# A change to a kernel

A Trainium2 kernel in Tile. Each change is traced through the code before it is run; then its result is given, and at the end why.

## The inputs

From the reference program:

~~~python
D_MODEL = 1024
BATCH = 1
SEQ = 256
DEPTH = 2
D_MIX = D_MODEL
D_ATTN = D_MIX // 2
D_POOL = D_MIX - D_ATTN
N_HEADS = 8
HEAD_DIM = D_ATTN // N_HEADS
ROT_DIM = HEAD_DIM // 4
ROPE_THETA = 500000.0
MOBA_BLOCK = 256
MOBA_TOPK = 3
Q_CHUNK = 32
POOL_WINDOWS = (2, 4, 8, 16)
N_POOL_GROUPS = len(POOL_WINDOWS)
POOL_GROUP = D_POOL // N_POOL_GROUPS
D_IN = 3 * D_ATTN + D_POOL
N_EXPERTS = 16
N_EXPERT_GROUPS = 4
EXPERTS_PER_GROUP = N_EXPERTS // N_EXPERT_GROUPS
TOP_K = 2
D_EXPERT = 512
DEEPNORM_ALPHA = (2 * DEPTH) ** 0.25
DEEPNORM_BETA = (8 * DEPTH) ** -0.25
N_MOD = 6
LN_EPS = 1e-5
NEG_INF = -1e30
kernel_name = "hymba_moba_pool_grouped_moe_deepnorm"
_drawn_inputs = setup_inputs
def setup_inputs(seed: int = 0) -> dict:
    key = jax.random.key(seed)
    ks = jax.random.split(key, 20)
    f32 = jnp.float32
    nrm = lambda k, shape, s: jax.random.normal(k, shape, f32) * s
    x = jax.random.normal(ks[0], (BATCH, SEQ, D_MODEL), f32)
    c = jax.random.normal(ks[1], (BATCH, D_MODEL), f32)
    w_mod = nrm(ks[2], (DEPTH, D_MODEL, N_MOD * D_MODEL), 0.5 * D_MODEL ** -0.5)
    b_mod = nrm(ks[3], (DEPTH, N_MOD * D_MODEL), 0.02)
    w_in = nrm(ks[4], (DEPTH, D_MODEL, D_IN), D_MODEL ** -0.5)
    col_scale = jnp.concatenate([jnp.ones((2 * D_ATTN,), f32),
                                 jnp.full((D_ATTN,), DEEPNORM_BETA, f32),
                                 jnp.ones((D_POOL,), f32)])
    w_in = w_in * col_scale
    w_pool = nrm(ks[5], (DEPTH, N_POOL_GROUPS, POOL_GROUP, POOL_GROUP), POOL_GROUP ** -0.5 * DEEPNORM_BETA)
    pool_scale = 1.0 + nrm(ks[6], (DEPTH, D_POOL), 0.1)
    w_out = nrm(ks[7], (DEPTH, D_MIX, D_MODEL), D_MIX ** -0.5 * DEEPNORM_BETA)
    ln1_g = 1.0 + nrm(ks[8], (DEPTH, D_MODEL), 0.05)
    ln1_b = nrm(ks[9], (DEPTH, D_MODEL), 0.02)
    w_router = nrm(ks[10], (D_MODEL, N_EXPERTS), D_MODEL ** -0.5)
    router_bias = nrm(ks[11], (N_EXPERTS,), 0.01)
    w_gate = nrm(ks[12], (DEPTH, N_EXPERTS, D_MODEL, D_EXPERT), D_MODEL ** -0.5)
    w_up = nrm(ks[13], (DEPTH, N_EXPERTS, D_MODEL, D_EXPERT), D_MODEL ** -0.5)
    w_down = nrm(ks[14], (DEPTH, N_EXPERTS, D_EXPERT, D_MODEL), D_EXPERT ** -0.5 * DEEPNORM_BETA)
    ln2_g = 1.0 + nrm(ks[15], (DEPTH, D_MODEL), 0.05)
    ln2_b = nrm(ks[16], (DEPTH, D_MODEL), 0.02)
    return {"x": x, "c": c, "w_mod": w_mod, "b_mod": b_mod, "w_in": w_in,
            "w_pool": w_pool, "pool_scale": pool_scale, "w_out": w_out,
            "ln1_g": ln1_g, "ln1_b": ln1_b, "w_router": w_router,
            "router_bias": router_bias, "w_gate": w_gate, "w_up": w_up,
            "w_down": w_down, "ln2_g": ln2_g, "ln2_b": ln2_b}
def setup_inputs(seed=0):
    import zlib
    import numpy as np
    out = dict(_drawn_inputs(seed))
    spreads = {}
    factors = {'b_mod': 3.182, 'pool_scale': 6.646}
    for name, (base, spread) in spreads.items():
        noise = np.random.default_rng([zlib.crc32(name.encode()), seed]).standard_normal(out[name].shape)
        drawn = base * np.exp(spread * noise) if base else spread * noise
        out[name] = __import__('jax').numpy.asarray(drawn.astype(out[name].dtype))
    for name, factor in factors.items():
        out[name] = (out[name] * factor).astype(out[name].dtype)
    return out
~~~

## The kernel

This version passes the check below. Parts that the changes do not touch are left out, as marked.

~~~python
import math
from contextlib import ExitStack
import concourse.bass as bass
import concourse.tile as tile
from concourse import mybir
from concourse._compat import with_exitstack
F = mybir.dt.float32
BF = mybir.dt.bfloat16
FR = mybir.dt.float32r
I32 = mybir.dt.int32
AF = mybir.ActivationFunctionType
OP = mybir.AluOpType
AX = mybir.AxisListType
D = 1024
S = 256
DEPTH = 2
# ... lines 17 to 21 left out
NPAIR = NE // 2
WINDOWS = (2, 4, 8, 16)
# ... lines 24 to 41 stand in the diff
                src()
                continue
            t = self.pool.tile([128, 2048], F, name="wr")
            v = t.rearrange("p (a b) -> p a b", a=src.shape[1])
# ... lines 46 to 51 stand in the diff
        del self.tiles[key]
        self.live -= 1
        self.pump()
@with_exitstack
def tile_trunk(ctx, tc, x, c, w_mod, b_mod, w_in, w_pool, pool_scale, w_out, ln1_g, ln1_b,
               w_router, router_bias, w_gate, w_up, w_down, ln2_g, ln2_b, rope_t, out):
# ... lines 58 to 67 stand in the diff
    psp = ctx.enter_context(tc.tile_pool(name="psp", bufs=8, space=bass.MemoryType.PSUM))
# ... lines 69 to 89 stand in the diff
    def add_pair(l, i):
        for nm, w in (("g", w_gate), ("u", w_up), ("d", w_down)):
            for q in range(2):
                for e in (2 * i, 2 * i + 1):
                    src = w[l, e].rearrange("(p k) n -> p k n", p=128)
                    k = src.shape[1] // 2
                    st.add((nm, l, e, q), src[:, q * k:(q + 1) * k, :])
    xt = big.tile([128, 2, D], F, name="xt")
    wps = {}
    def load_wp(l):
        wps[l] = const.tile([128, 4, 128], F, name="wp", bufs=1)
        nc.sync.dma_start(wps[l], w_pool[l].rearrange("g c e -> c g e"))
    add_mod(0, 1)
    st.add("x", lambda: nc.sync.dma_start(xt, x[0].rearrange("(t p) d -> p t d", p=128)))
# ... lines 104 to 114 stand in the diff
        for i in range(NPAIR):
            add_pair(l, i)
    cc = const.tile([128, 8], F, name="cc")
    nc.sync.dma_start(cc, c.rearrange("a (p k) -> (a p) k", k=8))
    st.pump()
    condT = const.tile([128, 8, 32], F, name="condT")
    P.memset(condT, 0.0)
    th = tiny.tile([128, 8], F, name="th")
    A.activation(th, cc, AF.Tanh, scale=0.5)
# ... lines 124 to 130 stand in the diff
    P.memset(zt[0:32], 0.0)
    for j, a in enumerate(norms):
        A.dma_start(zt[4 * j:4 * j + 4], a.rearrange("l (n d) -> (l n) d", n=2))
    for j, v in enumerate((2, 5)):
        A.dma_start(zt[16 + 4 * j:20 + 4 * j], b_mod[:, v * D:(v + 1) * D].rearrange("l (n d) -> l n d", n=2))
    psrow = const.tile([8, 128], F, name="psrow")
    A.dma_start(psrow, pool_scale.rearrange("l (g p) -> (l g) p", p=128))
    cs = const.tile([128, 2, 16], F, name="cs")
    A.dma_start(cs, rope_t)
    wr = const.tile([128, 8, 32], F, name="wr_")
    P.memset(wr, 0.0)
    A.dma_start(wr[:, :, 0:NE], w_router.rearrange("(p k) e -> p k e", k=8))
    rb = const.tile([128, NE], F, name="rb")
    A.dma_start(rb, bass.AP(tensor=router_bias.tensor, offset=router_bias.offset, ap=[[0, 128], [1, NE]]))
    jp = const.tile([128, 128], I32, name="jp")
    P.iota(jp, pattern=[[1, 128]], base=0, channel_multiplier=-1)
    ident = const.tile([128, 128], F, name="ident")
    V.tensor_scalar(ident, jp, 0.0, None, op0=OP.is_equal)
# ... lines 149 to 151 left out
    V.tensor_scalar(mask, jp, 0.0, NEG, op0=OP.is_gt, op1=OP.mult)
    tri = const.tile([128, 128], BF, name="tri")
    V.tensor_scalar(tri, jp, 0.0, None, op0=OP.is_gt)
# ... lines 155 to 158 left out
    slots = const.tile([128, 128], F, name="slots")
    P.iota(slots, pattern=[[1, 128]], base=-int(OFF), channel_multiplier=0, allow_small_or_imprecise_dtypes=True)
    selm = const.tile([128, 2], F, name="selm")
    V.tensor_add(selm, ident[:, 0:64:32], ident[:, 64:128:32])
    sel16 = const.tile([128, 32], F, name="sel16")
    V.reduce_sum(sel16, ident.rearrange("p (j e) -> p e j", e=32), axis=AX.X)
    before = const.tile([128, 4, 4], F, name="before")
# ... lines 166 to 172 left out
    P.iota(rcnt, pattern=[[0, 4], [1, 16]], base=1, channel_multiplier=0, allow_small_or_imprecise_dtypes=True)
    for g, w in enumerate(WINDOWS):
        V.tensor_scalar(rcnt[:, g], rcnt[:, g], float(w), None, op0=OP.min)
    V.reciprocal(rcnt, rcnt)
    pscol = const.tile([128, 8], F, name="pscol")
# ... lines 178 to 184 stand in the diff
        b = ps()
        bv = b[:, 0:256].rearrange("p (m k r) -> p m k r", m=2, k=8)
        for k in range(8):
# ... lines 188 to 193 stand in the diff
        T.matmul(z[0:96], id3[0:32], zt[0:32], start=True, stop=True)
        zr, zb = s2(), s2p.tile([128, 512], BF, name="s2")
        P.memset(rowz, 0.0)
        V.tensor_copy(zb[0:96], z[0:96])
        V.tensor_copy(rowz[0:32], zb[0:32])
        V.tensor_sub(zr[0:96], z[0:96], zb[0:96])
        V.tensor_copy(zb[0:96], zr[0:96])
        V.tensor_copy(rowz[32:64], zb[32:64])
        V.tensor_sub(zr[0:96], zr[0:96], zb[0:96])
        V.tensor_copy(rowz[64:96], zr[64:96])
        V.tensor_add(selz, ident[:, 0:32], ident[:, 32:64])
        V.tensor_add(selz, selz, ident[:, 64:96])
    colt = {}
    gb = {}
    macc = {}
    def mod_mm(l, v):
        acc = ps()
        for q in range(4):
            w = st.get(("m", l, v, q))
            for kk in range(2):
                for n in range(2):
                    j = 2 * kk + n
                    T.matmul(acc[32 * j:32 * j + 32, :], condT[:, 2 * q + kk, :], w[:, kk, n * 512:(n + 1) * 512],
                             start=(q == 0), stop=(q == 3))
            st.free(("m", l, v, q))
        macc[l, v] = acc
    def mod_fin(l, v):
        acc = macc.pop((l, v))
        part = prt.tile([128, 512], F, name="part")
        V.tensor_copy(part, acc)
        if v == 5:
            spread(l, v, [(selm[:, n:n + 1], part) for n in range(2)])
            return
        b = ps()
        for k in range(4):
            T.transpose(b[:, k * 128:(k + 1) * 128], part[:, k * 128:(k + 1) * 128], ident)
        col = const.tile([128, 8], F, name=f"col{v}", bufs=2)
        V.reduce_sum(col.rearrange("p (n k) -> p n k", n=2),
                     b.rearrange("p (k o n r) -> p n k o r", k=4, o=2, n=2)[:, :, :, :, 0], axis=AX.X)
        V.scalar_tensor_tensor(col, col, 1.0 if v == 1 else 0.0, bcol[:, 0, :, 6 * l + v], op0=OP.add, op1=OP.add)
        colt[l, v] = col
    def spread(l, v, parts):
        t = big.tile([128, D], F, name="gb")
        for n, (sel, src) in enumerate(parts):
            b = ps()
            r = 16 + 4 * (2, 5).index(v) + 2 * l + n
            T.matmul(b, sel.to_broadcast([128, 128]), src, start=True, stop=False)
# ... lines 241 to 249 stand in the diff
                k = 2 * q + kk
                if k == 0:
                    V.tensor_scalar(acc, w[:, kk], condT[:, k, 0:1], None, op0=OP.mult)
# ... lines 253 to 261 stand in the diff
        col = const.tile([128, 8], F, name=f"col{v}", bufs=2)
        for h in range(2):
            b = ps()
            for k in range(4):
                T.transpose(b[:, k * 128:(k + 1) * 128], acc[:, 4 * h + k::8], ident)
            V.reduce_sum(col[:, 4 * h:4 * h + 4], b.rearrange("p (k r) -> p k r", k=4), axis=AX.X)
        V.scalar_tensor_tensor(col, col, 1.0 if v == 4 else 0.0, bcol[:, 1, :, 6 * l + v], op0=OP.add, op1=OP.add)
        colt[l, v] = col
    def stats(src):
        b = tiny.tile([128, 2, 6], F, name="bn")
        for h in range(2):
            V.bn_stats(b[:, h, :], src[:, h * 512:(h + 1) * 512])
        return stats_end(b)
    def stats_end(b):
        mv = tiny.tile([128, 2], F, name="mv")
        V.bn_aggr(mv, b)
        rs = tiny.tile([128, 1], F, name="rs")
        V.tensor_scalar_add(rs, mv[:, 1:2], EPS)
        P.tensor_tensor(rs, rs, mhalf, op=OP.pow)
        return mv, rs
    def plain(dst, src):
        mv, rs = stats(src)
        V.tensor_scalar(dst, src, mv[:, 0:1], rs, op0=OP.subtract, op1=OP.mult)
    def affine(dst, src, tmp, G, B, st_=None):
        mv, rs = st_ or stats(src)
# ... lines 287 to 355 stand in the diff
                for cq in range(4):
                    T.transpose(b[:, cq * 128:(cq + 1) * 128], qk[:, t, n * 512 + cq * 128:n * 512 + (cq + 1) * 128], ident)
                (A.copy if n else V.tensor_copy)(dst[:, :, t * 128:(t + 1) * 128], b.rearrange("p (c s) -> p c s", c=4))
        b0 = [ps(), ps()]
        for cq in range(4):
            for o in range(2):
                T.matmul(b0[o][:, cq * 128:(cq + 1) * 128], qT[64 * o:64 * o + 64, cq, 0:128],
                         kT[64 * o:64 * o + 64, cq, 0:128], start=True, stop=True)
        b1 = [[ps(), ps()] for _ in range(2)]
        for cq in range(4):
            for o in range(2):
# ... lines 367 to 379 stand in the diff
            for o in range(2):
                v = bk[o].rearrange("p (c s) -> p c s", c=nh)
                V.tensor_add(v[:, :, n - 128:n], v[:, :, n - 128:n], mask[:, None, :].to_broadcast([128, nh, 128]))
                V.tensor_reduce(nm[:, o, 0:nh], v, axis=AX.X, op=OP.max, negate=True)
                for c_ in range(nh):
                    A.activation(Pt[:, c_, o], v[:, c_], AF.Exp, bias=nm[:, o, c_:c_ + 1], accum_out=sm[:, c_, o:o + 1])
            return sm
# ... lines 387 to 412 stand in the diff
            for hh in range(4):
                T.transpose(b[:, hh * 128:(hh + 1) * 128], P0h[:, 4 * j + hh], ident)
            A.copy(T0[:, 4 * j:4 * j + 4], b.rearrange("p (h s) -> p h s", h=4))
        b = ps()
        for cq in range(4):
            for o in range(2):
                h = 2 * cq + o
                T.matmul(b[64 * o:64 * o + 64, cq * 128:(cq + 1) * 128], vt[:, 0, h * 64:(h + 1) * 64], T0[:, h],
# ... lines 421 to 427 stand in the diff
                for q in (2, 3, 0, 1):
                    w = st.get(("out", l, q))
                    for kk in range(2):
                        k = 2 * q + kk
                        T.matmul(py[t][n], catT[:, k, t * 128:(t + 1) * 128], w[:, kk, n * 512:(n + 1) * 512],
                                 start=(q == 2 and kk == 0), stop=(q == 1 and kk == 1))
# ... lines 434 to 439 stand in the diff
            for j in range(2):
                b = ps()
                for hh in range(4):
                    T.transpose(b[:, hh * 128:(hh + 1) * 128], Ph[:, hh, j * 128:(j + 1) * 128], ident)
                A.copy(T1[j], b.rearrange("p (h s) -> p h s", h=4))
            b = ps()
            for c2 in range(2):
                for j in range(2):
                    for o in range(2):
                        hh = 2 * c2 + o
                        h = 4 * hf + hh
# ... lines 451 to 482 stand in the diff
        for k in range(8):
            j = k % 4
            T.matmul(bb[32 * j:32 * j + 32, 0:1], wr[:, k, :], sh2[:, k:k + 1], start=(k < 4), stop=(k >= 4))
        rbias = const.tile([128, 1], F, name="rbias", bufs=1)
        A.copy(rbias, bb[:, 0:1])
        turn(0)
        mod_mm(l, 5)
        norms_of(1)
        turn(1)
# ... lines 492 to 507 stand in the diff
            x1, x2 = r[:, :, 0:8], r[:, :, 8:16]
            co = cs[:, t:t + 1, 0:8].to_broadcast([128, 16, 8])
            si = cs[:, t:t + 1, 8:16].to_broadcast([128, 16, 8])
            tm = s2().rearrange("p (a h d) -> p a h d", a=4, d=8)
            V.tensor_mul(tm[:, 0], x1, co)
            V.tensor_mul(tm[:, 1], x2, si)
            V.tensor_mul(tm[:, 2], x2, co)
# ... lines 515 to 532 stand in the diff
    def pool_out(l, res, catT):
        wp = wps[l]
        for g2 in range(2):
            b = ps()
            for i in range(2):
                g = 2 * g2 + i
                T.matmul(b[:, i * 256:(i + 1) * 256], wp[:, g, :], res[g], start=True, stop=True)
            for i in range(2):
# ... lines 541 to 551 stand in the diff
            return tiny.tile([128] + shape, dt, name=name, bufs=1)
        mx = tn([2], "r_mx")
        sm = tn([2], "r_sm")
        V.tensor_reduce(mx, lg, axis=AX.X, op=OP.max, negate=True)
# ... lines 556 to 561 stand in the diff
        V.tensor_mul(sv, ex, sm[:, :, None].to_broadcast([128, 2, 16]))
        V.tensor_add(sv, sv, rb[:, None, :].to_broadcast([128, 2, 16]))
        gt = tn([8, 4, 4], "r_gt")
        eq = tn([8, 4, 4], "r_eq")
        si = se[:, :, :, None].to_broadcast([128, 8, 4, 4])
        sj = se[:, :, None, :].to_broadcast([128, 8, 4, 4])
        V.tensor_tensor(gt, sj, si, op=OP.is_gt)
        V.tensor_tensor(eq, sj, si, op=OP.is_equal)
        V.tensor_mul(eq, eq, before[:, None, :, :].to_broadcast([128, 8, 4, 4]))
        V.tensor_add(gt, gt, eq)
        rk = tn([8, 4], "r_rk")
        V.reduce_sum(rk, gt, axis=AX.X)
        tp = tn([8, 4], "r_tp")
        V.scalar_tensor_tensor(tp, rk, 1.5, se, op0=OP.is_lt, op1=OP.mult)
# ... lines 576 to 578 left out
        V.reduce_max(gm, gs, axis=AX.X)
# ... lines 580 to 582 left out
        V.reduce_max(gm, fg, axis=AX.X)
# ... lines 584 to 597 left out
        V.scalar_tensor_tensor(posm, M, -OFF, pos, op0=OP.mult, op1=OP.add)
        if l + 1 < DEPTH:
            mod_mm(l + 1, 0)
        def rest():
# ... lines 602 to 605 left out
            V.tensor_scalar(mx, mx, 0.5, None, op0=OP.mult)
            V.tensor_mul(gates, gates, mx[:, :, None].to_broadcast([128, 2, 16]))
            cnt = tiny.tile([128, 17], I32, name="r_cnt", bufs=1)
            V.tensor_copy(cnt[:, 0:16], pc[:, 0:16])
            V.reduce_max(cnt[:, 16:17], pc[:, 0:16], axis=AX.X)
            return gates, cnt
# ... lines 612 to 618 stand in the diff
            Sx = s2p.tile([128, 2, 4, 64], FR, name="s2")
            V.tensor_tensor(Sx, slots[:, None, None, 0:64].to_broadcast([128, 2, 4, 64]),
                            posm[:, :, e0:e0 + 4, None].to_broadcast([128, 2, 4, 64]), op=OP.is_equal)
# ... lines 622 to 628 stand in the diff
                    n = 0
                    for t in range(2):
                        for xs in (xh, xl):
                            T.matmul(b[:, k * 256:(k + 1) * 256], xs[:, t, 2 * h + k::8],
                                     Sx[:, t].rearrange("p e s -> p (e s)"), start=(n == 0), stop=(n == 3))
# ... lines 634 to 640 stand in the diff
                    else:
                        A.activation(o, b[:, k * 256:(k + 1) * 256], AF.Identity, scale=sc2[:, kk:kk + 1],
                                     bias=sh2[:, kk:kk + 1])
            XE[i] = XE[i + 1] = xe
        def scatter(i):
            e0 = 2 * i
            Sg = s2().rearrange("p (t e s) -> p t e s", t=2, e=4)
            V.tensor_mul(Sg, SX[i].bitcast(F), gates[:, :, e0:e0 + 4, None].to_broadcast([128, 2, 4, 64]))
            for j in range(2):
                b = ps()
                for t in range(2):
                    T.transpose(b[:, t * 128:(t + 1) * 128], Sg[:, t, 2 * j:2 * j + 2].rearrange("p e s -> p (e s)"), ident)
                so = s1p.tile([128, S], FR, name="sT", bufs=3)
                V.tensor_scalar(so, b[:, 0:S], 0.0, None, op0=OP.is_gt)
                gc = tiny.tile([128, 1], F, name="gc", bufs=3)
                V.reduce_sum(gc, b[:, 0:S], axis=AX.X)
                STt[i + j], GC[i + j] = so, gc
        def gate_up(i):
            bs = {}
            for nm in ("g", "u"):
                bs[nm] = ps()
                for q in range(2):
# ... lines 663 to 673 stand in the diff
            a = s2()
            V.tensor_mul(a, th, bs["u"])
            ACT[i] = a
        def act_t(i):
            b = ps()
            for k in range(4):
                T.transpose(b[:, k * 128:(k + 1) * 128], ACT[i][:, k::4], ident)
            a = s2().rearrange("p (k s) -> p k s", k=4)
# ... lines 682 to 688 stand in the diff
                    k = 2 * q + kk
                    for n in range(2):
                        for j in range(2):
                            T.matmul(bo[n][64 * j:64 * j + 64, :], AT[i][:, k, 64 * j:64 * j + 64],
                                     st.get(("d", l, 2 * i + j, q))[:, kk, n * 512:(n + 1) * 512],
# ... lines 694 to 707 stand in the diff
                for n in range(2):
                    c0 = slice(n * 512, (n + 1) * 512)
                    b = ps()
# ... lines 711 to 729 stand in the diff
                onehot(i + 1)
                gather(i + 1)
                act_t(i)
                scatter(i + 1)
            else:
# ... lines 735 to 741 stand in the diff
            Sx = s2p.tile([128, 2, 128], FR, name="s2")
            V.tensor_tensor(Sx[:, :, 0:n], slots[:, None, 0:n].to_broadcast([128, 2, n]),
                            pe[:, :, None].to_broadcast([128, 2, n]), op=OP.is_equal)
            Sg = s2(256).rearrange("p (t s) -> p t s", t=2)
            V.tensor_mul(Sg[:, :, 0:n], Sx[:, :, 0:n].bitcast(F), gates[:, :, e, None].to_broadcast([128, 2, n]))
            xe = xo.rearrange("p (k s) -> p k s", k=8)
            for h in range(2):
                b = ps()
                for k in range(4):
                    m = 0
                    for t in range(2):
                        for xs in (xh, xl):
# ... lines 754 to 756 left out
                for k in range(4):
                    kk = 4 * h + k
                    V.tensor_scalar(xe[:, kk, 0:n], b[:, k * 128:k * 128 + n], sc2[:, kk:kk + 1], sh2[:, kk:kk + 1],
# ... lines 760 to 765 left out
            bs = []
            for w in (w_gate, w_up):
                acc = ps()
# ... lines 769 to 785 left out
            bo = [ps(), ps()]
            for k in range(4):
                t_ = (w0, w1)[k % 2]
                P.dma_start(t_, w_down[l, e].rearrange("(p k) n -> p k n", p=128)[:, k, :])
                for m in range(2):
                    T.matmul(bo[m][0:n, :], aT[:, k, 0:n], t_[:, m * 512:(m + 1) * 512], start=(k == 0), stop=(k == 3))
            o = xo
            for m in range(2):
                V.tensor_mul(o[0:n, m * 512:(m + 1) * 512], bo[m][0:n], g2[0:n, m * 512:(m + 1) * 512])
            for t in range(2):
                for m in range(2):
                    b = ps()
                    T.matmul(b, sg[0:n, t * 128:(t + 1) * 128], o[0:n, m * 512:(m + 1) * 512], start=True, stop=True)
                    V.tensor_add(xt[:, t, m * 512:(m + 1) * 512], xt[:, t, m * 512:(m + 1) * 512], b)
        most = nc.values_load(cnt[0:1, 16:17], min_val=0, max_val=S)
        with tc.If(most > CAP):
            for e in range(NE):
                ce = nc.values_load(cnt[0:1, e:e + 1], min_val=0, max_val=S)
                with tc.If(ce > CAP):
                    over(e, CAP, 128)
                    with tc.If(ce > CAP + 128):
# ... lines 807 to 823 stand in the diff
    import numpy as np
    inv = np.float32(500000.0) ** (-(np.arange(8, dtype=np.float32) * np.float32(2.0) / np.float32(16)))
    ang = np.arange(S, dtype=np.float32)[:, None] * inv[None, :].astype(np.float32)
    t = np.concatenate([np.cos(ang), np.sin(ang)], axis=1).astype(np.float32)
    return np.ascontiguousarray(t.reshape(2, 128, 16).transpose(1, 0, 2))
def kernel(**inputs):
# ... lines 830 to 838 left out
    for name in _INS + ["rope"]:
        a = _np.ascontiguousarray(inputs[name])
        arrays[f"in_{name}_dram"] = a
        args.append(nc.dram_tensor(f"in_{name}_dram", a.shape, _mybir.dt.from_np(a.dtype), kind="ExternalInput").ap())
    args.append(nc.dram_tensor("out_0_dram", (1, S, D), _mybir.dt.float32, kind="ExternalOutput").ap())
# ... lines 844 to 847 left out
~~~

## The check

Each version is built for the chip and then run in the instruction-level simulator with its race detector on. The run must end, and the outputs must be finite and agree with the reference within bounds. A version can fail by a data race, a semaphore race, a deadlock, NaN or inf, wrong values, a read of memory that it has not written, or a refusal by the build. The simulator fills memory that was never written with NaN and refuses most reads of bytes that still belong to an earlier tile. Tile gives a tile its slot at its first write; tiles of one tag take their slots in the order in which the code first writes them, while other ready work may be reordered; a deadlock over slots is found when the kernel is built.

## Change 1, to the kernel above

~~~diff
--- before.py
+++ after.py
@@ -24,18 +24,18 @@
 ALPHA = (2 * DEPTH) ** 0.25
 EPS = 1e-5
 NEG = -1e30
-RING = 14
+NS = 18
 OFF = 1000.0
 class Stream:
-    def __init__(self, nc, pool, slots):
-        self.nc, self.pool, self.slots = nc, pool, slots
+    def __init__(self, nc, pool, limit):
+        self.nc, self.pool, self.limit = nc, pool, limit
         self.items, self.tiles = [], {}
         self.issued = 0
         self.live = 0
     def add(self, key, src):
         self.items.append((key, src))
     def pump(self):
-        while self.issued < len(self.items) and self.live < self.slots:
+        while self.issued < len(self.items) and self.live < self.limit:
             key, src = self.items[self.issued]
             self.issued += 1
             if callable(src):
@@ -46,6 +46,9 @@
             self.nc.sync.dma_start(v, src)
             self.tiles[key] = v
             self.live += 1
+    def allow(self, limit):
+        self.limit = limit
+        self.pump()
     def get(self, key):
         return self.tiles[key]
     def free(self, key):
@@ -58,10 +61,9 @@
     nc = tc.nc
     V, A, P, T = nc.vector, nc.scalar, nc.gpsimd, nc.tensor
     const = ctx.enter_context(tc.tile_pool(name="const", bufs=1))
-    ring = ctx.enter_context(tc.tile_pool(name="ring", bufs=RING))
+    ring = ctx.enter_context(tc.tile_pool(name="ring", bufs=NS))
     big = ctx.enter_context(tc.tile_pool(name="big", bufs=1))
-    s4p = ctx.enter_context(tc.tile_pool(name="s4p", bufs=8))
-    s2p = ctx.enter_context(tc.tile_pool(name="s2p", bufs=6))
+    s2p = ctx.enter_context(tc.tile_pool(name="s2p", bufs=7))
     prt = ctx.enter_context(tc.tile_pool(name="prt", bufs=1))
     s1p = ctx.enter_context(tc.tile_pool(name="s1p", bufs=3))
     tiny = ctx.enter_context(tc.tile_pool(name="tiny", bufs=2))
@@ -69,21 +71,22 @@
     ctx.enter_context(tc.manual_schedule())
     def ps():
         return psp.tile([128, 512], F, name="ps")
-    def s4(n=1024):
-        t = s4p.tile([128, 1088], F, name="s4")
-        return t[:, :n]
+    def slot(dt=F):
+        return ring.tile([128, 2048], dt, name="wr")
     def s2(n=512):
         return s2p.tile([128, 512], F, name="s2")[:, :n]
-    st = Stream(nc, ring, RING)
+    st = Stream(nc, ring, NS - 1)
     def add_mod(l, v):
         for q in range(4):
             st.add(("m", l, v, q), w_mod[l].rearrange("(p k) n -> p k n", k=8)
                    [:, 2 * q:2 * q + 2, v * D:(v + 1) * D])
     def add_in(l):
-        for h in range(2):
-            for q in range(4):
-                st.add(("in", l, h, q), w_in[l].rearrange("(k p) n -> p k n", p=128)
-                       [:, 2 * q:2 * q + 2, h * D:(h + 1) * D])
+        w = w_in[l].rearrange("(k p) n -> p k n", p=128)
+        for q in range(4):
+            st.add(("in", l, "qk", q), w[:, 2 * q:2 * q + 2, 0:D])
+        for i, nm in ((3, "p"), (2, "v")):
+            for q in range(2):
+                st.add(("in", l, nm, q), w[:, 4 * q:4 * q + 4, i * 512:(i + 1) * 512])
     def add_out(l):
         for q in (2, 3, 0, 1):
             st.add(("out", l, q), w_out[l].rearrange("(k p) n -> p k n", p=128)[:, 2 * q:2 * q + 2, :])
@@ -104,11 +107,11 @@
     add_mod(0, 0)
     for l in range(DEPTH):
         add_in(l)
-        add_mod(l, 2)
         st.add(("wp", l), lambda l=l: load_wp(l))
+        for v in (2, 4, 3):
+            add_mod(l, v)
         add_out(l)
-        for v in (4, 3, 5):
-            add_mod(l, v)
+        add_mod(l, 5)
         if l + 1 < DEPTH:
             add_mod(l + 1, 1)
             add_mod(l + 1, 0)
@@ -124,7 +127,7 @@
     V.tensor_scalar(th, th, 0.5, 0.5, op0=OP.mult, op1=OP.add)
     V.tensor_mul(condT[:, :, 0], th, cc)
     NV = DEPTH * 6
-    brow = s4p.tile([128, 1088], F, name="s4")[:, 0:D]
+    brow = slot()[:, 0:D]
     A.dma_start(brow[0:NV], b_mod.rearrange("l (v d) -> (l v) d", d=D))
     norms = (ln1_g, ln1_b, ln2_g, ln2_b)
     zt = prt.tile([128, 512], F, name="part")
@@ -178,7 +181,7 @@
     bcol = const.tile([128, 2, 8, 16], F, name="bcol")
     rowz = const.tile([128, 512], BF, name="rowz")
     selz = const.tile([128, 32], BF, name="selz")
-    def late_consts():
+    def bias_cols():
         t_ = ps()
         T.transpose(t_[:, 0:8], psrow, ident[0:8, 0:8])
         A.copy(pscol, t_[:, 0:8])
@@ -188,6 +191,7 @@
             T.transpose(bv[:, 0, k, 0:NV], brow[0:NV, k * 128:(k + 1) * 128], ident[0:NV, 0:NV])
             T.transpose(bv[:, 1, k, 0:NV], brow[0:NV, k::8], ident[0:NV, 0:NV])
         A.copy(bcol[:, :, :, 0:NV], bv[:, :, :, 0:NV])
+    def row_parts():
         z = ps()
         id3 = s2(96)
         V.tensor_copy(id3[0:32].rearrange("p (g r) -> p g r", g=3), ident[0:32, None, 0:32].to_broadcast([32, 3, 32]))
@@ -241,9 +245,7 @@
             T.matmul(b, selz[:, r:r + 1].to_broadcast([128, 128]), rowz, start=False, stop=True)
             A.copy(t[:, n * 512:(n + 1) * 512], b)
         gb[l, v] = t
-    vacc = {}
-    def mod_dve(l, v):
-        acc = s4()
+    def mod_dve(l, v, acc):
         for q in range(4):
             w = st.get(("m", l, v, q))
             for kk in range(2):
@@ -253,9 +255,7 @@
                 else:
                     V.scalar_tensor_tensor(acc, w[:, kk], condT[:, k, 0:1], acc, op0=OP.mult, op1=OP.add)
             st.free(("m", l, v, q))
-        vacc[l, v] = acc
-    def mod_dve_fin(l, v):
-        acc = vacc.pop((l, v))
+    def mod_dve_fin(l, v, acc):
         if v == 2:
             spread(l, v, [(onesf, acc[:, n * 512:(n + 1) * 512]) for n in range(2)])
             return
@@ -287,69 +287,78 @@
         V.scalar_tensor_tensor(tmp, src, mv[:, 0:1], G, op0=OP.subtract, op1=OP.mult)
         V.scalar_tensor_tensor(dst, tmp, rs, B, op0=OP.mult, op1=OP.add)
     def norm_rows(l, j):
-        ts = []
-        for a in (j, j + 1):
-            t = s4()
+        w = slot()
+        ts = [w[:, 0:D], w[:, D:2 * D]]
+        for i, t in enumerate(ts):
             for n in range(2):
-                r = 4 * a + 2 * l + n
+                r = 4 * (j + i) + 2 * l + n
                 b = ps()
                 T.matmul(b, selz[:, r:r + 1].to_broadcast([128, 128]), rowz, start=True, stop=True)
                 A.copy(t[:, n * 512:(n + 1) * 512], b)
-            ts.append(t)
         return ts
-    def mixer(l):
-        hT = big.tile([128, 8, S], F, name="hT")
-        xn = big.tile([128, 2, D], F, name="xn")
+    def enter(l, t, hT, xn):
+        plain(xn[:, t], xt[:, t])
+        for h in range(2):
+            b = ps()
+            for k in range(4):
+                kk = 4 * h + k
+                T.transpose(b[:, k * 128:(k + 1) * 128], xn[:, t, kk * 128:(kk + 1) * 128], ident)
+            for k in range(4):
+                kk = 4 * h + k
+                o, i = hT[:, kk, t * 128:(t + 1) * 128], b[:, k * 128:(k + 1) * 128]
+                if h and t:
+                    V.tensor_scalar(o, i, colt[l, 1][:, kk:kk + 1], colt[l, 0][:, kk:kk + 1], op0=OP.mult, op1=OP.add)
+                else:
+                    A.activation(o, i, AF.Identity, scale=colt[l, 1][:, kk:kk + 1], bias=colt[l, 0][:, kk:kk + 1])
+    def mixer(l, hT, xn, ready):
+        pq = [[ps(), ps()] for _ in range(2)]
         for t in range(2):
-            plain(xn[:, t], xt[:, t])
-        if l == 0:
-            mod_fin(0, 0)
-        for k2 in range(4):
-            b = ps()
-            for k in range(2):
-                for t in range(2):
-                    kk = 2 * k2 + k
-                    T.transpose(b[:, k * 256 + t * 128:k * 256 + t * 128 + 128], xn[:, t, kk * 128:(kk + 1) * 128], ident)
-            for k in range(2):
-                kk = 2 * k2 + k
-                if k2 % 2:
-                    V.tensor_scalar(hT[:, kk, :], b[:, k * 256:(k + 1) * 256], colt[l, 1][:, kk:kk + 1],
-                                    colt[l, 0][:, kk:kk + 1], op0=OP.mult, op1=OP.add)
-                else:
-                    A.activation(hT[:, kk, :], b[:, k * 256:(k + 1) * 256], AF.Identity,
-                                 scale=colt[l, 1][:, kk:kk + 1], bias=colt[l, 0][:, kk:kk + 1])
-        qk = big.tile([128, 2, D], F, name="xn")
-        pq = [[ps(), ps()] for _ in range(2)]
-        for q in range(4):
-            w = st.get(("in", l, 0, q))
-            for kk in range(2):
-                for t in range(2):
+            ready(t)
+            for q in range(4):
+                w = st.get(("in", l, "qk", q))
+                for kk in range(2):
                     for n in range(2):
                         k = 2 * q + kk
                         T.matmul(pq[t][n], hT[:, k, t * 128:(t + 1) * 128], w[:, kk, n * 512:(n + 1) * 512],
                                  start=(k == 0), stop=(k == 7))
-            st.free(("in", l, 0, q))
+                if t:
+                    st.free(("in", l, "qk", q))
+        acc2 = slot()
+        acc = {2: acc2[:, 0:D], 4: acc2[:, D:2 * D]}
+        mod_dve(l, 2, acc[2])
+        acc3 = slot()
+        acc[3] = acc3[:, 0:D]
+        if l:
+            mod_dve(l, 4, acc[4])
+            mod_dve(l, 3, acc[3])
+        qk = big.tile([128, 2, D], F, name="xn")
         for t in range(2):
             A.activation(qk[:, t, 0:512], pq[t][0], AF.Copy, scale=DH ** -0.5)
-            V.tensor_copy(qk[:, t, 512:1024], pq[t][1])
-        mod_dve(l, 2)
+            A.copy(qk[:, t, 512:1024], pq[t][1])
         rope(qk)
+        if not l:
+            mod_dve(l, 4, acc[4])
         pp = [ps(), ps()]
-        for q in range(4):
-            w = st.get(("in", l, 1, q))
-            for kk in range(2):
-                k = 2 * q + kk
+        for q in range(2):
+            w = st.get(("in", l, "p", q))
+            for kk in range(4):
+                k = 4 * q + kk
                 for g in range(4):
-                    T.matmul(pp[g // 2][:, (g % 2) * 256:(g % 2) * 256 + 256],
-                             w[:, kk, 512 + g * 128:512 + (g + 1) * 128], hT[:, k, :],
+                    T.matmul(pp[g // 2][:, (g % 2) * 256:(g % 2) * 256 + 256], w[:, kk, g * 128:(g + 1) * 128], hT[:, k, :],
                              start=(k == 0 and g % 2 == 0), stop=(k == 7), skip_group_check=True)
-        pz = s4(1088).rearrange("p (g s) -> p g s", g=4)
+            st.free(("in", l, "p", q))
+        zw = slot()
+        pz = zw[:, 0:1088].rearrange("p (g s) -> p g s", g=4)
+        SB = zw[:, 1088:1904].rearrange("p (g s) -> p g s", g=3)
+        SA = slot()[:, 0:1088].rearrange("p (g s) -> p g s", g=4)
         P.memset(pz[:, :, 0:16], 0.0)
         for t in range(2):
             A.copy(pz[:, 2 * t:2 * t + 2, 16:272], pp[t].rearrange("p (g s) -> p g s", g=2))
-        pr = pool(pz)
-        kT = s4().rearrange("p (c s) -> p c s", c=4)
-        qT = s4().rearrange("p (c s) -> p c s", c=4)
+        pr = pool(pz, SA, SB)
+        w = slot()
+        qT = w[:, 0:D].rearrange("p (c s) -> p c s", c=4)
+        kT = w[:, D:2 * D].rearrange("p (c s) -> p c s", c=4)
+        T0 = w[:, 0:D].rearrange("p (h s) -> p h s", h=8)
         for t in range(2):
             for n, dst in ((0, qT), (1, kT)):
                 b = ps()
@@ -367,13 +376,13 @@
                 T.matmul(b1[cq // 2][o][:, (cq % 2) * 256:(cq % 2) * 256 + 256], qT[64 * o:64 * o + 64, cq, 128:256],
                          kT[64 * o:64 * o + 64, cq, :], start=True, stop=True)
         pv = [ps(), ps()]
-        for q in range(4):
-            w = st.get(("in", l, 1, q))
-            for kk in range(2):
-                k = 2 * q + kk
+        for q in range(2):
+            w = st.get(("in", l, "v", q))
+            for kk in range(4):
+                k = 4 * q + kk
                 for t in range(2):
-                    T.matmul(pv[t], hT[:, k, t * 128:(t + 1) * 128], w[:, kk, 0:512], start=(k == 0), stop=(k == 7))
-            st.free(("in", l, 1, q))
+                    T.matmul(pv[t], hT[:, k, t * 128:(t + 1) * 128], w[:, kk, :], start=(k == 0), stop=(k == 7))
+            st.free(("in", l, "v", q))
         def softmax(Pt, bk, n, nh):
             nm = tiny.tile([128, 2, 4], F, name="nm", bufs=3)
             sm = tiny.tile([128, 4, 2], F, name="sm", bufs=3)
@@ -387,26 +396,21 @@
         def normal(eng, Pt, sm, n, nh):
             V.reciprocal(sm[:, 0:nh], sm[:, 0:nh])
             eng.tensor_mul(Pt, Pt, sm[:, 0:nh, :, None].to_broadcast([128, nh, 2, n]))
-        P0 = s4().rearrange("p (c o s) -> p c o s", c=4, o=2)
+        w = slot()
+        vt = w[:, 0:D].rearrange("p (t d) -> p t d", t=2)
+        P0 = w[:, D:2 * D].rearrange("p (c o s) -> p c o s", c=4, o=2)
         sm0 = softmax(P0, b0, 128, 4)
         normal(V, P0, sm0, 128, 4)
-        P1 = []
+        w = slot()
+        P1 = [w[:, hf * D:(hf + 1) * D].rearrange("p (c o s) -> p c o s", c=2, o=2) for hf in range(2)]
         for hf in range(2):
-            P1.append(s4().rearrange("p (c o s) -> p c o s", c=2, o=2))
             sm1 = softmax(P1[hf], b1[hf], 256, 2)
             normal(V, P1[hf], sm1, 256, 2)
-        vt = s4().rearrange("p (t d) -> p t d", t=2)
         for t in range(2):
             A.copy(vt[:, t], pv[t])
-        mod_dve_fin(l, 2)
-        g1 = gb[l, 2]
-        for q in (2, 3, 0, 1):
-            w = st.get(("out", l, q))
-            P.tensor_mul(w, w, g1[:, None, :].to_broadcast([128, 2, D]))
-        for v in (4, 3):
-            mod_dve(l, v)
+        if not l:
+            mod_dve(l, 3, acc[3])
         catT = big.tile([128, 8, S], F, name="hT")
-        T0 = s4().rearrange("p (h s) -> p h s", h=8)
         P0h = P0.rearrange("p c o s -> p (c o) s")
         for j in range(2):
             b = ps()
@@ -421,7 +425,6 @@
                          start=True, stop=True, skip_group_check=True)
         A.copy(catT[:, 0:4, 0:128], b.rearrange("p (c s) -> p c s", c=4))
         pool_out(l, pr, catT)
-        G, B = norm_rows(l, 0)
         py = [[ps(), ps()] for _ in range(2)]
         def out_mm(t):
             for n in range(2):
@@ -434,6 +437,7 @@
                     if t == 1 and n == 1:
                         st.free(("out", l, q))
         out_mm(0)
+        mod_dve_fin(l, 2, acc[2])
         for hf in range(2):
             T1 = [s2().rearrange("p (h s) -> p h s", h=4) for _ in range(2)]
             Ph = P1[hf].rearrange("p c o s -> p (c o) s")
@@ -451,32 +455,32 @@
                         T.matmul(b[64 * o:64 * o + 64, c2 * 128:(c2 + 1) * 128], vt[:, j, h * 64:(h + 1) * 64], T1[j][:, hh],
                                  start=(j == 0), stop=(j == 1), skip_group_check=True)
             A.copy(catT[:, 2 * hf:2 * hf + 2, 128:256], b[:, 0:256].rearrange("p (c s) -> p c s", c=2))
-        mod_dve_fin(l, 4)
-        mod_dve_fin(l, 3)
-        sc2, sh2 = colt[l, 4], colt[l, 3]
+        mod_dve_fin(l, 4, acc[4])
+        mod_dve_fin(l, 3, acc[3])
+        st.allow(NS - 4)
+        G, B = norm_rows(l, 0)
+        sc2, sh2, g1 = colt[l, 4], colt[l, 3], gb[l, 2]
         wrp = const.tile([128, 8, 32], F, name="wrp", bufs=1)
         P.tensor_mul(wrp, wr, sc2[:, :, None].to_broadcast([128, 8, 32]))
-        nh_ = big.tile([128, 2, D], FR, name="xn")
-        xnT = [s4().rearrange("p (k s) -> p k s", k=4) for _ in range(2)]
-        xn2 = []
+        w = slot()
+        xn2 = [w[:, t * D:(t + 1) * D] for t in range(2)]
+        xnT = slot().rearrange("p (k s) -> p k s", k=8)
         def norms_of(t):
-            s_ = s4()
+            z = xn2[t]
             bn = tiny.tile([128, 2, 6], F, name="bn")
             for n in range(2):
                 c0 = slice(n * 512, (n + 1) * 512)
-                V.scalar_tensor_tensor(s_[:, c0], xt[:, t, c0], ALPHA, py[t][n], op0=OP.mult, op1=OP.add)
-                V.bn_stats(bn[:, n, :], s_[:, c0])
-            affine(xt[:, t], s_, s_, G, B, stats_end(bn))
-            z = s4()
+                V.tensor_mul(z[:, c0], py[t][n], g1[:, c0])
+                V.scalar_tensor_tensor(z[:, c0], xt[:, t, c0], ALPHA, z[:, c0], op0=OP.mult, op1=OP.add)
+                V.bn_stats(bn[:, n, :], z[:, c0])
+            affine(xt[:, t], z, z, G, B, stats_end(bn))
             plain(z, xt[:, t])
-            xn2.append(z)
-            P.tensor_scalar(xt[:, t], xt[:, t], ALPHA, None, op0=OP.mult)
         def turn(t):
             for h in range(2):
                 b = ps()
                 for k in range(4):
                     T.transpose(b[:, k * 128:(k + 1) * 128], xn2[t][:, 4 * h + k::8], ident)
-                A.copy(xnT[h][:, :, t * 128:(t + 1) * 128], b.rearrange("p (k s) -> p k s", k=4))
+                A.copy(xnT[:, 4 * h:4 * h + 4, t * 128:(t + 1) * 128], b.rearrange("p (k s) -> p k s", k=4))
         out_mm(1)
         norms_of(0)
         bb = ps()
@@ -492,16 +496,17 @@
         bl = ps()
         for k in range(8):
             j = k % 4
-            T.matmul(bl[32 * j:32 * j + 32, 0:S], wrp[:, k, :], xnT[k // 4][:, k % 4, :], start=(k < 4), stop=(k >= 4))
+            T.matmul(bl[32 * j:32 * j + 32, 0:S], wrp[:, k, :], xnT[:, k, :], start=(k < 4), stop=(k >= 4))
         rpart = s2(S)
         A.activation(rpart, bl[:, 0:S], AF.Identity, bias=rbias)
         xh = big.tile([128, 2, D], FR, name="hT")
-        xl = nh_
-        for t in range(2):
-            A.copy(xh[:, t], xn2[t])
-        for t in range(2):
-            P.tensor_sub(xl[:, t], xn2[t], xh[:, t].bitcast(F))
-        return xh, xl, rpart
+        xl = big.tile([128, 2, D], FR, name="xn")
+        def split():
+            for t in range(2):
+                A.copy(xh[:, t], xn2[t])
+            for t in range(2):
+                P.tensor_sub(xl[:, t], xn2[t], xh[:, t].bitcast(F))
+        return xh, xl, rpart, split
     def rope(qk):
         for t in range(2):
             r = qk[:, t].rearrange("p (h d) -> p h d", d=DH)
@@ -515,18 +520,16 @@
             V.tensor_mul(tm[:, 3], x1, si)
             V.tensor_sub(x1, tm[:, 0], tm[:, 1])
             V.tensor_add(x2, tm[:, 2], tm[:, 3])
-    def pool(pz):
-        SA = s4(1088).rearrange("p (g s) -> p g s", g=4)
-        SB = s4(1088).rearrange("p (g s) -> p g s", g=4)
+    def pool(pz, SA, SB):
         P.tensor_add(SA[:, :, 1:272], pz[:, :, 1:272], pz[:, :, 0:271])
-        P.tensor_add(SB[:, 1:4, 3:272], SA[:, 1:4, 3:272], SA[:, 1:4, 1:270])
-        P.tensor_add(SA[:, 2:4, 7:272], SB[:, 2:4, 7:272], SB[:, 2:4, 3:268])
-        P.tensor_add(SB[:, 3, 16:272], SA[:, 3, 16:272], SA[:, 3, 8:264])
+        P.tensor_add(SB[:, :, 3:272], SA[:, 1:4, 3:272], SA[:, 1:4, 1:270])
+        P.tensor_add(SA[:, 2:4, 7:272], SB[:, 1:3, 7:272], SB[:, 1:3, 3:268])
+        P.tensor_add(SB[:, 2, 16:272], SA[:, 3, 16:272], SA[:, 3, 8:264])
         res = []
         for g, w in enumerate(WINDOWS):
-            s_ = (SA, SB)[g % 2][:, g]
+            s_ = SB[:, g - 1] if g % 2 else SA[:, g]
             P.tensor_mul(s_[:, 16:32], s_[:, 16:32], rcnt[:, g])
-            P.tensor_scalar(s_[:, 32:272], s_[:, 32:272], 1.0 / w, None, op0=OP.mult)
+            P.tensor_scalar(s_[:, 32:272], s_[:, 32:272], 1.0 / w, 0.0, op0=OP.mult, op1=OP.add)
             P.tensor_sub(s_[:, 16:272], s_[:, 16:272], pz[:, g, 16:272])
             res.append(s_[:, 16:272])
         return res
@@ -541,11 +544,12 @@
                 g = 2 * g2 + i
                 A.activation(catT[:, 4 + g, :], b[:, i * 256:(i + 1) * 256], AF.Identity,
                              scale=pscol[:, 4 * l + g:4 * l + g + 1])
-    def router(l, rpart):
+    def router(l, rpart, split):
         pl = ps()
         lg = pl[:, 0:32].rearrange("p (t e) -> p t e", t=2)
         for t in range(2):
             T.matmul(lg[:, t], rpart[:, t * 128:(t + 1) * 128], sel16[:, 0:NE], start=True, stop=True)
+        mod_fin(l, 5)
         if l + 1 < DEPTH:
             mod_mm(l + 1, 1)
         def tn(shape, name, dt=F):
@@ -556,6 +560,7 @@
         ex = tn([2, 16], "r_ex")
         for t in range(2):
             A.activation(ex[:, t], lg[:, t], AF.Exp, bias=mx[:, t:t + 1], accum_out=sm[:, t:t + 1])
+        split()
         V.reciprocal(sm, sm)
         se = tn([8, 4], "r_se")
         sv = se.rearrange("p (t g) e -> p t (g e)", t=2)
@@ -612,7 +617,7 @@
         return posm, rest
     def experts(l, xh, xl, posm, rest):
         sc2, sh2 = colt[l, 4], colt[l, 3]
-        XE, GC, STt, ACT, AT, O = {}, {}, {}, {}, {}, {}
+        XE, GC, STt, GU, ACT, AT, O = {}, {}, {}, {}, {}, {}, {}
         SX = {}
         def onehot(i):
             e0 = 2 * i
@@ -622,7 +627,7 @@
             SX[i] = Sx
         def gather(i):
             Sx = SX[i]
-            xe = [s4().rearrange("p (k s) -> p k s", k=4) for _ in range(2)]
+            xe = slot().rearrange("p (k s) -> p k s", k=8)
             for h in range(4):
                 b = ps()
                 for k in range(2):
@@ -634,7 +639,7 @@
                             n += 1
                 for k in range(2):
                     kk = 2 * h + k
-                    o = xe[kk // 4][:, kk % 4]
+                    o = xe[:, kk]
                     if h % 2:
                         V.tensor_scalar(o, b[:, k * 256:(k + 1) * 256], sc2[:, kk:kk + 1], sh2[:, kk:kk + 1],
                                         op0=OP.mult, op1=OP.add)
@@ -663,11 +668,14 @@
                     for kk in range(4):
                         for j in range(2):
                             c0 = 128 * (i % 2) + 64 * j
-                            T.matmul(bs[nm][64 * j:64 * j + 64, :], XE[i][q][:, kk, c0:c0 + 64],
+                            T.matmul(bs[nm][64 * j:64 * j + 64, :], XE[i][:, 4 * q + kk, c0:c0 + 64],
                                      st.get((nm, l, 2 * i + j, q))[:, kk, :], start=(q == 0 and kk == 0),
                                      stop=(q == 1 and kk == 3))
                     for j in range(2):
                         st.free((nm, l, 2 * i + j, q))
+            GU[i] = bs
+        def silu(i):
+            bs = GU.pop(i)
             th = s2()
             A.activation(th, bs["g"], AF.Tanh, scale=0.5)
             V.scalar_tensor_tensor(th, th, 1.0, bs["g"], op0=OP.add, op1=OP.mult)
@@ -682,7 +690,6 @@
             A.copy(a, b.rearrange("p (k s) -> p k s", k=4))
             AT[i] = a
         def down(i):
-            g2 = gb[l, 5]
             bo = [ps(), ps()]
             for q in range(2):
                 for kk in range(2):
@@ -694,14 +701,14 @@
                                      start=(k == 0), stop=(k == 3))
                 for j in range(2):
                     st.free(("d", l, 2 * i + j, q))
-            o = s4()
-            oh = s4p.tile([128, 1088], FR, name="s4")
-            ol = s4p.tile([128, 1088], FR, name="s4")
+            w = slot(FR)
+            oh, ol = w[:, 0:D], w[:, D:2 * D]
             for n in range(2):
                 c0 = slice(n * 512, (n + 1) * 512)
-                V.scalar_tensor_tensor(o[:, c0], bo[n], GC[i], g2[:, c0], op0=OP.mult, op1=OP.mult)
-                A.copy(oh[:, c0], o[:, c0])
-                V.tensor_sub(ol[:, c0], o[:, c0], oh[:, c0].bitcast(F))
+                o = s2()
+                V.scalar_tensor_tensor(o, bo[n], GC[i], g2[:, c0], op0=OP.mult, op1=OP.mult)
+                A.copy(oh[:, c0], o)
+                V.tensor_sub(ol[:, c0], o, oh[:, c0].bitcast(F))
             O[i] = (oh, ol)
         def combine(i):
             for t in range(2):
@@ -711,19 +718,25 @@
                     for j, o in enumerate(O[i]):
                         T.matmul(b, STt[i][:, t * 128:(t + 1) * 128], o[:, c0], start=(j == 0), stop=(j == 1))
                     V.tensor_add(xt[:, t, c0], xt[:, t, c0], b)
+        g2 = gb[l, 5]
+        st.allow(NS - 1)
         onehot(0)
         gather(0)
         gates, cnt = rest()
-        mod_fin(l, 5)
-        g2 = gb[l, 5]
-        scatter(0)
-        if l + 1 < DEPTH:
-            mod_fin(l + 1, 1)
-            mod_fin(l + 1, 0)
+        for t in range(2):
+            A.activation(xt[:, t], xt[:, t], AF.Copy, scale=ALPHA)
         for i in range(NPAIR):
             if i == NPAIR - 1:
+                st.allow(NS - 5)
                 nrm = norm_rows(l, 2)
             gate_up(i)
+            if i == 0:
+                st.allow(NS - 2)
+                scatter(0)
+                if l + 1 < DEPTH:
+                    mod_fin(l + 1, 1)
+                    mod_fin(l + 1, 0)
+            silu(i)
             if i:
                 combine(i - 1)
             if i % 2 and i + 1 < NPAIR:
@@ -735,7 +748,9 @@
                 act_t(i)
             down(i)
         combine(NPAIR - 1)
-        xo, w0, w1 = s4(), s4(), s4()
+        w_ = slot()
+        w0, w1 = w_[:, 0:D], w_[:, D:2 * D]
+        xo = slot()[:, 0:D]
         def over(e, base, n):
             pe = tiny.tile([128, 2], F, name="o_pe", bufs=1)
             V.tensor_scalar(pe, posm[:, :, e], -float(base), None, op0=OP.add)
@@ -807,17 +822,30 @@
                         over(e, CAP + 128, S - CAP - 128)
         return nrm
     mod_mm(0, 1)
-    late_consts()
-    mod_fin(0, 1)
-    mod_mm(0, 0)
+    bias_cols()
     for l in range(DEPTH):
-        xh, xl, rpart = mixer(l)
-        r = router(l, rpart)
-        G, B = experts(l, xh, xl, *r)
-        for t in range(2):
-            affine(xt[:, t], xt[:, t], s4(), G, B)
-            if l == DEPTH - 1:
-                nc.sync.dma_start(out[0, t * 128:(t + 1) * 128, :], xt[:, t])
+        hT = big.tile([128, 8, S], F, name="hT")
+        xn = big.tile([128, 2, D], F, name="xn")
+        if l == 0:
+            mod_mm(0, 0)
+            mod_fin(0, 1)
+            mod_fin(0, 0)
+            def ready(t):
+                enter(0, t, hT, xn)
+                if t:
+                    row_parts()
+        else:
+            def ready(t):
+                affine(xt[:, t], xt[:, t], xn[:, t], *nrm)
+                enter(l, t, hT, xn)
+        st.allow(NS - 7)
+        xh, xl, rpart, split = mixer(l, hT, xn, ready)
+        r = router(l, rpart, split)
+        nrm = experts(l, xh, xl, *r)
+    w = slot()
+    for t in range(2):
+        affine(xt[:, t], xt[:, t], w[:, t * D:(t + 1) * D], *nrm)
+        nc.sync.dma_start(out[0, t * 128:(t + 1) * 128, :], xt[:, t])
 _INS = ["x", "c", "w_mod", "b_mod", "w_in", "w_pool", "pool_scale", "w_out", "ln1_g", "ln1_b", "w_router",
         "router_bias", "w_gate", "w_up", "w_down", "ln2_g", "ln2_b"]
 def _rope_table():
~~~

### Trace

1. Diff in order, no judgement.
 - Constants and Stream: `RING = 14` becomes `NS = 18`; the limit is variable through `allow`.
 - Pools: `s4p` (8 bufs) is removed, `s2p` goes from 6 to 7, ring from 14 to 18 slots of 8 KiB.
 - `slot()` takes scratch from ring tag `wr`; `s4()` is gone; the stream starts at limit 17.
 - `add_in`: keys "qk", "p", "v". Stream order per layer: qk, p, v, wp, m2, m4, m3, out, m5.
 - `brow` moves to `slot()`. `late_consts` splits into `bias_cols` and `row_parts`.
 - `mod_dve` and `mod_dve_fin` take `acc`; `norm_rows` uses one slot; `enter` is new.
 - Mixer: matmuls per t, packed scratch slots, g1 applied to the output instead of to the weights, `split` deferred into the router.
 - Pool: SB has 3 groups. Router: `mod_fin(l, 5)` moves here.
 - Experts: `xe` and `oh`/`ol` in single slots, `silu` separated, ALPHA scaling moved to A, several `allow` calls.
 - Top level: `mod_mm(0, 1)`, `bias_cols()`, `mod_mm(0, 0)`, `mod_fin(0, 1)`, `mod_fin(0, 0)`, with `row_parts()` inside `ready(1)`.

2. Space. Per partition, the ring grows by 4 × 8192 = 32768 B and s2p by 2048 B. The removed s4p held 8 × 4352 = 34816 B. The net change is 0.

3. Ring at the start. The first pump writes m(0,1) 4, m(0,0) 4, qk 4, p 2, v 2, m2 q0: 17 tiles. `brow` is the 18th. `bias_cols` reads `brow` last. `mod_mm(0, 1)` frees and pumps 4, each pumped tile reusing a freed slot. The count stays at 18 at most.

4. Ring in mixer(0). `allow(11)` meets live = 17: qk 4, p 2, v 2, m2 4, m4 4, m3 1. The qk frees leave 13. `mod_dve(0, 2)` goes 12, 11, then 10 to 11 twice. Scratch by `mod_dve(0, 3)` is acc2, acc3, zw, SA, qT/kT, vt/P0, P1, which is 7; 11 + 7 = 18. Are m3's four tiles issued before `mod_dve(l, 3, ...)`? m3 q1 and q2 are pumped during m2, and q3 during m4. They exist under their keys.

5. Ring in experts(0). With limit 16, plus XE and O, the sum is 18. At i = 7 `nrm = norm_rows(l, 2)` comes with 16 live, XE[7] and O[6]: 19. Does this lock? The first `A.copy` into that slot waits, but gate_up(7) runs on T with weights and XE already written. The banks are 4 for the norm rows plus 2 for g and u, below 8. The first finished weight is released without needing that copy, so this is a wait and not a cycle where engines advance separately. Layer 1 at the same point holds only 12 weights.

6. Tag `gb` (bufs 1). gb[l,2] is read by `V.tensor_mul(z[:, c0], py[t][n], g1[:, c0])` in both `norms_of` calls. `mod_fin(l, 5)`, in the router, writes the next tile only after them. The order of writes and reads closes it.

7. Tag `part` in pool `prt`, bufs=1. Who uses it? `zt = prt.tile([128, 512], F, name="part")` is first written by `P.memset(zt[0:32], 0.0)` and the `A.dma_start(zt[...])` loads. Its last reader is `T.matmul(z[0:96], id3[0:32], zt[0:32], ...)`, formerly in `late_consts`, now in `row_parts`. The other user is `part = prt.tile([128, 512], F, name="part")` in `mod_fin`, first written by `V.tensor_copy(part, acc)`.

8. Order before the change: `mod_mm(0, 1)`, `late_consts()` (reads zt, which is then dead), `mod_fin(0, 1)` (writes part). One slot sufficed. Order after: `mod_mm(0, 1)`, `bias_cols()`, `mod_mm(0, 0)`, `mod_fin(0, 1)`, `mod_fin(0, 0)`, then mixer, `ready(0)`, `enter(0, 0)`, qk matmuls for t = 0, `ready(1)`, `enter(0, 1)`, `row_parts()`. So `part` asks for the only slot while zt still has a reader ahead.

9. Does `bias_cols` read zt instead? It reads `psrow` and `brow`, not `zt`. The `row_parts` hunk marker sits right above `z = ps()`, so the zt matmul belongs to `row_parts`.

10. Could reordering save it, with `T.matmul(z...)` running before `V.tensor_copy(part, acc)`? Its inputs `id3` and `zt`, and `ident` behind `id3`, do not depend on part, so the V copy into id3 might be ready early. But `z = ps()` is a tile of tag `ps`, and tiles of that tag are first written in code order. Ahead of z stands `b = ps()` in `mod_fin(0, 1)`, first written by `T.transpose(b[...], part[...], ident)`, which reads `part`. Also ahead are the banks of `enter(0, 0)`, whose outputs need `colt[0, 1]` from `mod_fin`, and the pq banks of t = 0, fed from hT.

11. The cycle is then: part's slot waits for zt's release; the release waits for the z matmul; z's first write waits behind the first write of `mod_fin`'s `b`; that transpose reads `part`. In plain program order V closes it too: the `part` copy stands ahead of `V.tensor_copy(id3...)`. No choice of order among ready work breaks either loop.

12. Is a second slot possible? `prt` is opened with `bufs=1`, unchanged in the diff's context, and both tiles carry name "part" with the same shape and dtype. There is only one slot.

13. Remaining places, briefly. SB indices: SB[:, 0:3] holds groups 1 to 3. `SA[:, 2:4] <- SB[:, 1:3]` and `SB[:, 2] <- SA[:, 3]` match the old group numbers, and `SB[:, g - 1]` gives g = 1 and 3. T0 overlays qT, which is read by the b0 and b1 matmuls earlier; same tile, tracked. g1 multiplies the column n*512 of py, algebraically equal to scaling w_out's columns. ALPHA is applied to xt before the first `combine`, and `plain` has read the unscaled xt. `gather` reads `xh` and `xl` after `split()`. PSUM peaks at b0 2 + b1 4 + pv 2 = 8, all evacuated without a further bank. No fault is seen in these.

14. Weighing. The ring counts fit, with one wait at i = 7 that resolves. The single slot of tag `part` is asked for by `mod_fin(0, 1)` before zt's last read in `row_parts`, and the ordered `ps` tag makes the cycle certain on every schedule. It is met at the very start of the kernel, before any value could go wrong. The forecast is a slot deadlock, found when the kernel is built.

Verdict before the run: it deadlocks (chance of passing: 4 in 100).

### Result

The version deadlocked.

~~~text
DeadlockException: Deadlock detected!
Tile part_260 (needed by I-261, InstTensorCopy from kernel.py::227) is waiting for a slot of tag 'part' (without tag= or offset=, a tile's tag is its name) of pool 'prt' (bufs=1); all of that tag's slots are held by part_129.
If the tiles on a line above must be live at the same time, raise bufs= for their tag or give some of them another tag.
  line 872, in kernel: with _tile.TileContext(nc) as tc:
~~~

## Trying a fix

Steps 7, 8 and 11 already found it: `part_129` is `zt`, `part_260` is `mod_fin`'s `part`, and I-261 is its `V.tensor_copy(part, acc)`, refused by the one slot of `prt`. The long-lived `zt` needs storage outside tag 'part'; `s2p` has room until `row_parts`.

~~~diff
--- before.py
+++ after.py
@@ -131,5 +131,5 @@
     A.dma_start(brow[0:NV], b_mod.rearrange("l (v d) -> (l v) d", d=D))
     norms = (ln1_g, ln1_b, ln2_g, ln2_b)
-    zt = prt.tile([128, 512], F, name="part")
+    zt = s2()
     P.memset(zt[0:32], 0.0)
     for j, a in enumerate(norms):
~~~

`mod_fin` becomes the only user of tag 'part', so each copy waits only for earlier finished work. `zt` keeps its shape and type, and no pool grows. In `row_parts` tag 's2' holds `zt`, `id3`, `zr` and `zb`, 4 of 7 slots, with no earlier printed user of it. The first matmul there releases `zt`. The remaining risk is a ring or bank fault later in the change, hidden by this stop; the counts point to a pass. Chance of passing: 77 in 100.

The patched version passed the check.

The run confirms that the slot conflict is gone and that the rest of the change passes with it; no run tested another hunk alone, and the patched version was not run on a chip. The patch cures the fault. It gives up no part of the change: `zt` holds one of the 7 slots of tag 's2' until `row_parts` has read it. The try's 4 of 7 slots is only an upper bound: `zb` and `zr` are first written after the `z` matmul, which is the last reader of `zt` and `id3`, so the four never hold slots together.

## Why change 1 failed

The rule that decides the case is that a tag has one slot per buffer, taken at a tile's first write and held until its last access. It comes from the stated slot behaviour and the message. Before the change `late_consts()` stood ahead of `mod_fin(0, 1)`, so `zt` had met its last reader before the next tile of its tag was written, and `bufs=1` was enough.

On a chip. The build stops while the instructions are being ordered, so no program exists and nothing reaches a chip.

The trace in hindsight. The forecast was right, by the real cause. Steps 7 and 8 decided it, and step 10 showed that reordering does not help, because the `ps` tag keeps `z` behind a bank whose writer reads `part`. The last sentence of step 11 holds for both loops. The second loop rests on program order on V, which `tc.manual_schedule()` keeps: `V.tensor_copy(id3...)`, although it does not depend on `part`, may not be ordered ahead of the `part` copy. The loop through the `ps` tag is likewise one that reordering cannot break.

Recounted and holding: 34816 B removed against 32768 + 2048 B added; 17 live tiles at the start and 13 after the qk frees. The patched version keeps the rest of the change, so its pass settles the doubts of steps 4, 5, 6 and 13, including the 19 tiles against 18 slots at i = 7, as far as the check goes. No second fault showed.

To carry over. When a setup block is split and part of it is moved behind other calls, list each tile whose last reader moved, and count it with the tiles of its tag that are first written in between and must be live with it against the tag's `bufs`. Where they exceed it, check whether the moved reader can still run before the first write that finds no slot. If that reader depends on this write, directly or through the order of another tag, the build deadlocks.
